# Hybrid sparse-attention layers, then modulated attention with product-key expert lookup

A Trainium2 kernel in raw Bass, and a series of changes to it. Each change is traced through the code, then its result is given.

The kernel first runs the attention of the context tokens, then a loop of `DEPTH` turns in which `first_block` works on `x` while `context_experts` gathers expert rows for the context, and last two layers of attention and experts on the latents. Each `Stage` collects steps for five `Lane` lists, one per engine, and plays them in one `Block`; `run` ends in `all_engine_barrier`, which also clears the stage's semaphores. A step increments its lane's semaphore by 1 and a DMA its `Count` by 16, and `waits` picks the counts that `play` turns into `wait_ge` calls. PSUM pairs and the gather slots of `context_experts` are handed round by `Turns`, which gives each taker the counts of the last readers. `Pace` estimates times at build time, to choose where the steps of `context_experts` fall among those of `first_block`.

## The inputs

The reference program's inputs, by name, type and shape:

~~~text
x: float32 [1, 256, 1024]
w_in: float32 [2, 1024, 3476]
b_if: float32 [2, 8]
conv_qk: float32 [2, 4, 1024]
m_norm: float32 [2, 512]
moba_qk_norm: float32 [2, 2, 64]
nsa_q_norm: float32 [2, 64]
nsa_k_norm: float32 [2, 3, 64]
cmp_pe: float32 [2, 2, 32, 64]
cmp_w1: float32 [2, 2, 2048, 128]
cmp_w2: float32 [2, 2, 128, 64]
w_out: float32 [2, 1024, 1024]
norm_mix: float32 [2, 1024]
norm_ffn: float32 [2, 1024]
w_ff1: float32 [2, 1024, 4096]
w_ff2: float32 [2, 4096, 1024]
c_2: float32 [1, 1024]
ctx_2: float32 [1, 256, 1024]
c_ctx_2: float32 [1024]
ada_w_2: float32 [2, 1024, 6144]
ada_b_2: float32 [2, 6144]
norm1_gain_2: float32 [2, 1024]
norm2_gain_2: float32 [2, 1024]
w_qkv_2: float32 [2, 1024, 1536]
q_norm_gain_2: float32 [2, 128]
k_norm_gain_2: float32 [2, 128]
w_o_2: float32 [2, 1024, 1024]
attn_sinks_2: float32 [1, 8]
peer_w_q_2: float32 [2, 1024, 2048]
peer_sub_keys_2: float32 [2, 2, 128, 128]
peer_u_2: float32 [2, 16384, 1024]
peer_v_2: float32 [2, 16384, 1024]
~~~

## The kernel

This version passes the check below. Parts that the changes do not touch are left out, as marked.

~~~python
from contextlib import ExitStack
import numpy as np
import concourse.bass as bass
from concourse import mybir
P = 128
F32 = mybir.dt.float32
U32 = mybir.dt.uint32
ALU = mybir.AluOpType
ACT = mybir.ActivationFunctionType
AX = mybir.AxisListType.X
D = 1024
KT = D // P
S = 256
NT = S // P
DEPTH = 2
EPS = 1e-6
NEG = -1e30
EXP_MAX = 80.0
MW, MH, MD = 512, 4, 128
HD = 64
NG = 22
IF0 = 4 * MW
NAT0 = IF0 + 2 * MH
NAT = NG * HD + 12
D_IN = NAT0 + NAT
D_FF = 4 * D
NC_CMP = S // 16 - 1
CMP_H = 128
H2, KV2, HD2 = 8, 2, 128
N_MOD = 6
PH, TOPK, NK = 8, 16, 128
NE = NK * NK
COLUMN_US, RECIP_US, SMALL_US, STEP_US = 4 / 2400, 1 / 240, 0.1, 0.1
DMA_BYTES_PER_US, DMA_START_US, DMA_LATENCY_US, GATHER_START_US = 3.6e5, 0.1, 2.0, 1.0
GAP_US = [2.4, 1.7]
GELU_C = 2.0 * float(np.sqrt(2.0 / np.pi))
CONST_COLS = {}
def constant_table():
# ... lines 39 to 55 left out
    col = np.tile(np.arange(64), S // 64).astype(np.float32)
# ... lines 57 to 61 left out
    parts["iota"] = np.tile(np.arange(TOPK), (P, 1))
# ... lines 63 to 73 left out
CONSTS = constant_table()
class Pace:
    def __init__(self):
        self.ends, self.bus = {}, 0.0
        self.gathered, self.gap = 0.0, GAP_US[0]
        self.beside, self.ready, self.inside = None, 0.0, False
    def put_beside(self, steps):
        self.beside, self.ready = steps, 0.0
    def advance(self, now):
# ... lines 83 to 90 left out
        self.inside = False
    def of(self, after):
        t = 0.0
        for a in after:
            if isinstance(a, list):
                t = max(t, self.of(a))
            elif a is not None:
                t = max(t, self.ends.get((id(a[0]), a[1]), 0.0))
        return t
    def step(self, lane, us, after, count):
        lane.clock = max(lane.clock, self.of(after)) + us
        self.ends[(id(count[0]), count[1])] = lane.clock + STEP_US
    def transfer(self, lane, us, after, count):
        start = max(lane.clock, self.of(after))
        lane.clock = start + DMA_START_US
        self.bus = max(self.bus, start + DMA_LATENCY_US) + us
        self.ends[(id(count[0]), count[1])] = self.bus
class Lane:
    def __init__(self, sem, pace=None):
        self.sem, self.n, self.steps, self.seen = sem, 0, [], {}
        self.pace, self.clock = pace, 0.0
    def waits(self, after):
        need = {}
        todo = list(after)
        while todo:
            a = todo.pop()
            if a is None:
                continue
            if isinstance(a, list):
                todo += a
                continue
            sem, v = a
            key = id(sem)
            if self.seen.get(key, 0) < v and (key not in need or need[key][1] < v):
                need[key] = (sem, v)
        for key, (_, v) in need.items():
            self.seen[key] = v
        return list(need.values())
    def do(self, fn, *after):
        if self.pace is not None:
            self.pace.advance(max(self.clock, self.pace.of(after)))
            self.pace.step(self, fn.__dict__.get("us", SMALL_US), after, (self.sem, self.n + 1))
        self.n += 1
        self.steps.append((fn, self.waits(after), self.sem, 1))
        return (self.sem, self.n)
    def dma(self, count, out, in_, *after, scattered=False):
        count.n += 16
        if self.pace is not None:
            self.pace.transfer(self, int(np.prod(in_.shape)) * 4 / DMA_BYTES_PER_US, after, (count.sem, count.n))
        self.steps.append((lambda e: e.dma_start(out, in_, allow_slow_non_contiguous=scattered), self.waits(after), count.sem, 16))
        return (count.sem, count.n)
    def play(self, e):
        for fn, waits, sem, by in self.steps:
            for s, v in waits:
                e.wait_ge(s, v)
            fn(e).then_inc(sem, by)
class Count:
    def __init__(self, sem):
        self.sem, self.n = sem, 0
class Turns:
    def __init__(self, bufs):
        self.bufs, self.free, self.i = bufs, [[] for _ in bufs], 0
    def take(self):
        i = self.i % len(self.bufs)
        self.i += 1
        free, self.free[i] = self.free[i], None
        assert free is not None, "a buffer is taken before its last reader is known"
        return i, self.bufs[i], free
    def done(self, i, *counts):
        self.free[i] = list(counts)
class Stage:
    def __init__(self, nc, sems, psum, pace=None):
        self.nc, self.sems, self.used, self.pace = nc, sems, 0, pace
        self.pe, self.dve, self.act, self.pool, self.sp = (Lane(self.sem(), pace) for _ in range(5))
        self.soft = []
        self.ps = Turns([psum[:, 2 * i:2 * i + 2, :] for i in range(4)])
    def sem(self):
        self.used += 1
        return self.sems[self.used - 1]
    def count(self):
        return Count(self.sem())
    def play_pool(self, e):
        self.pool.play(e)
        if self.soft:
            for c in self.soft:
                e.wait_ge(c.sem, c.n)
            e.dma_reset()
    def run(self):
        with self.nc.Block() as block:
            block.sync(lambda e: self.sp.play(e))
            block.scalar(lambda e: self.act.play(e))
            block.vector(lambda e: self.dve.play(e))
            block.gpsimd(self.play_pool)
            block.tensor(lambda e: self.pe.play(e))
        self.nc.all_engine_barrier(sems_to_clear=range(self.sems[0].num, self.sems[self.used - 1].num + 1))
class Stream:
    def __init__(self, st, ring, plan):
        self.st, self.ring, self.plan = st, ring, plan
        self.counts = [st.count() for _ in ring]
# ... lines 190 to 207 left out
    def take(self):
        self.at += 1
        return self.loaded[self.at - 1]
    def done(self, *counts):
        self.load(*counts)
def timed(fn, out, per_column=1 / 960):
    fn.us = int(np.prod(out.shape[1:])) * per_column + SMALL_US
    return fn
def mm_group(pairs):
    def fn(e):
        last = None
        for out, terms in pairs:
            for i, (a, b) in enumerate(terms):
                last = e.matmul(out, a, b, start=(i == 0), stop=(i == len(terms) - 1))
        return last
    fn.us = sum(len(terms) * int(np.prod(terms[0][1].shape[1:])) for _, terms in pairs) * COLUMN_US
    return fn
def turned(items, ident):
    def fn(e):
        last = None
        for out, a in items:
            last = e.transpose(out, a, ident[0:a.shape[0], 0:a.shape[0]])
        return last
    fn.us = len(items) * P * COLUMN_US
    return fn
def ts(out, a, s1, s2, op0, op1=None):
    if op1 is None:
        return timed(lambda e: e.tensor_scalar(out, a, s1, None, op0), out)
    return timed(lambda e: e.tensor_scalar(out, a, s1, s2, op0, op1), out)
def tt(out, a, b, op):
    return timed(lambda e: e.tensor_tensor(out, a, b, op), out)
def stt(out, a, s, b, op0, op1):
    return timed(lambda e: e.scalar_tensor_tensor(out=out, in0=a, scalar=s, in1=b, op0=op0, op1=op1), out)
def red(out, a, op, negate=False):
    if negate:
        return timed(lambda e: e.tensor_reduce(out, a, AX, op, negate=True), a)
    return timed(lambda e: e.tensor_reduce(out, a, AX, op), a)
def cp(out, a):
    return timed(lambda e: e.tensor_copy(out, a), out)
def af(out, a, func, bias=None, scale=1.0, acc=None):
    def fn(e):
        kw = {} if acc is None else {"accum_out": acc}
        if bias is not None:
            kw["bias"] = bias
        return e.activation(out, a, func, scale=scale, **kw)
    return timed(fn, out, 1 / 1400)
def recip(out, a):
    return timed(lambda e: e.reciprocal(out, a), out, RECIP_US)
def flat(ap, pattern, **kw):
    return ap.rearrange(pattern, **kw)
def wide(ap, shape, *axes):
    for a in axes:
        ap = ap.unsqueeze(a)
    return ap.to_broadcast(shape)
class Memory:
    def __init__(self, nc, ctx, prefix=""):
        self.nc, self.ctx, self.prefix = nc, ctx, prefix
    def __call__(self, name, shape, dt=F32):
        return self.ctx.enter_context(self.nc.sbuf_tensor(f"sb_{self.prefix}{name}", shape, dt))
def rms_scale(st, out, ss, width, n, m05, *after):
    a = st.dve.do(ts(out, ss, 1.0 / width, EPS, ALU.mult, ALU.add), *after)
    return st.pool.do(tt(out, out, m05, ALU.pow), a)
def sigmoid_of(st, out, a, *after):
    t = st.dve.do(ts(out, a, -EXP_MAX, None, ALU.max), *after)
    t = st.act.do(af(out, out, ACT.Exp, scale=-1.0), t)
    t = st.dve.do(ts(out, out, 1.0, None, ALU.add), t)
    return st.dve.do(recip(out, out), t)
def in_turn(steps, width):
    waiting, running = list(steps), []
    while waiting or running:
        while waiting and len(running) < width:
            running.append(waiting.pop(0))
        for g in list(running):
            try:
                next(g)
            except StopIteration:
                running.remove(g)
def first_block(st, sb, A, C, x, ring, l):
# ... lines 286 to 308 left out
    QN = arena[:, 0:3072].rearrange("p (t s d) -> p t s d", t=NT, d=HD)
    QT = arena[:, 3072:6144].rearrange("p (s n) -> p s n", n=S)
# ... lines 311 to 316 left out
    at_small = [0]
    def sm(n, rows=P):
        a = at_small[0]
        at_small[0] += n
        return small[0:rows, a:a + n]
# ... lines 322 to 346 left out
    def norm_to_T(gain_col, *after):
        ss, rs = sm(NT), sm(NT)
        a = [act.do(af(hn[:, t, :], x[:, t, :], ACT.Square, acc=ss[:, t:t + 1]), *after) for t in range(NT)]
        r = rms_scale(st, rs, ss, D, NT, C("m05")[:, 0:NT], a)
        ready = []
        for t in range(NT):
            b = dve.do(ts(hn[:, t, :], x[:, t, :], rs[:, t:t + 1], None, ALU.mult), r)
            i, ps, free = st.ps.take()
            c = pe.do(turned([(ps[:, k // 4, (k % 4) * P:(k % 4 + 1) * P], hn[:, t, k * P:(k + 1) * P]) for k in range(KT)], ident), b, free)
            d = dve.do(tt(hT[:, :, t * P:(t + 1) * P], flat(ps, "p b (k n) -> p (b k) n", k=4),
                          wide(cols[:, :, gain_col:gain_col + 1], [P, KT, P]), ALU.mult), c, have_cols)
            st.ps.done(i, d)
            ready.append(d)
        return ready
# ... lines 361 to 382 left out
    def natural(out, w, landed, c0, n, off=0):
        i, ps, free = st.ps.take()
        t = pe.do(mm_group([(ps[:, t, 0:n], [(hT[:, k, t * P:(t + 1) * P], w[:, k, c0:c0 + n]) for k in range(KT)])
                            for t in range(NT)]), landed, ready_h, free)
        return i, ps, t
# ... lines 388 to 508 left out
    for tl in range(NT):
# ... lines 510 to 516 left out
        u = dve.do(tt(rd, x1, sin, ALU.mult), slots)
        dve.do(tt(x1, ra, rb, ALU.subtract), u)
        roped = dve.do(tt(x2, rc, rd, ALU.add), u)
    have_QT = []
    for q in range(6):
        i, ps, free = st.ps.take()
        a = pe.do(turned([(ps[:, b, t * P:(t + 1) * P], QN[:, t, 4 * q + 2 * b:4 * q + 2 * b + 2, :].rearrange("p s d -> p (s d)"))
                          for b in range(2) for t in range(NT)], ident), roped, free)
        b = act.do(af(QT[:, 2 * q:2 * q + 2, :], ps[:, :, 0:S], ACT.Copy), a)
        st.ps.done(i, b)
        have_QT.append(b)
    cb5 = cb[:, :].rearrange("p (c j n) -> p c j n", c=2, j=16)
    for c in range(2):
        for half in range(2):
            r = slice(64 * half, 64 * half + 64)
            tok = QT[r, 10 + c, :].rearrange("p (n q) -> p q n", q=16)
            for g in range(2):
                cbs = dve.do(tt(cb5[r, c, 8 * g:8 * g + 8, :], tok[:, half::2, g:g + NC_CMP],
                                wide(peT[r, 16 * c + 8 * g:16 * c + 8 * g + 8], [64, 8, NC_CMP], 2), ALU.add), have_QT, have_pe)
    w, landed = ws.take()
    i, ps, free = st.ps.take()
    t = pe.do(mm_group([(ps[:, 0, 16 * c:16 * c + NC_CMP], [(w[:, c, j, :], cb5[:, c, j, :]) for j in range(16)]) for c in range(2)]), cbs, landed, free)
    hidden = t
    ws.done(t)
    gt = sm(24).rearrange("p (t g) -> p t g", t=NT)
    g1 = sigmoid_of(st, gt, N[:, :, NG * HD:NG * HD + 12], have_N)
    gate = lambda t, b: wide(gt[:, t, 4 * b:4 * b + 4], [P, 4, HD], 2)
    yn = lambda t: mix[:, t, 768:1024].rearrange("p (h d) -> p h d", h=4)
    half_of = lambda h: slice(64 * (h % 2), 64 * (h % 2) + 64)
    y_done = [None] * NT
    def compression(i, ps, t):
        hid = sm(32).rearrange("p (c n) -> p c n", c=2)[:, :, 0:NC_CMP]
        sg = sm(32).rearrange("p (c n) -> p c n", c=2)[:, :, 0:NC_CMP]
        t = act.do(af(hid, ps[:, 0, 0:32].rearrange("p (c n) -> p c n", c=2)[:, :, 0:NC_CMP], ACT.Copy), t)
        st.ps.done(i, t)
        yield
        t = sigmoid_of(st, sg, hid, t)
        t = dve.do(tt(hid, hid, sg, ALU.mult), t)
        yield
        i, ps, free = st.ps.take()
        t = pe.do(mm_group([(ps[0:NC_CMP, 0, c * HD:(c + 1) * HD], [(hid[:, c, :], cw2[:, c, :])]) for c in range(2)]), t, have_par, free)
        kv = sb["kv"]
        kcn, vcn, ksq = kv[0:NC_CMP, 0:HD], kv[0:NC_CMP, HD:2 * HD], kv[0:NC_CMP, 2 * HD:4 * HD]
        t = dve.do(cp(kv[0:NC_CMP, 0:2 * HD], ps[0:NC_CMP, 0, 0:2 * HD]), t)
        have_vc = t
        st.ps.done(i, t)
        kss = sm(1)[0:NC_CMP]
        t = dve.do(tt(ksq[:, 0:HD], kcn, kcn, ALU.mult), t)
        t = dve.do(red(kss, ksq[:, 0:HD], ALU.add), t)
# ... lines 566 to 615 left out
    def attend(f, q0, k0, v_of, t):
# ... lines 617 to 657 left out
        bufs.done(bi, e, y_done[t] if f else None)
        mixed.append(e)
    kinds = ((0, lambda h: 2 + h // 2, lambda h: 8 + h), (4, lambda h: 6, lambda h: 19), (4, lambda h: 7, lambda h: 21))
    in_turn([compression(i, ps, t)] + [attend(f, *kind, t) for f, kind in enumerate(kinds) for t in range(NT)], 4)
    ready = []
    for t in range(NT):
        i, ps, free = st.ps.take()
        c = pe.do(turned([(ps[:, k // 4, (k % 4) * P:(k % 4 + 1) * P], mix[:, t, k * P:(k + 1) * P]) for k in range(KT)], ident), mixed, free)
        d = dve.do(tt(hT[:, 0:4, t * P:(t + 1) * P], ps[:, 0, :].rearrange("p (k n) -> p k n", k=4),
                      wide(cols[:, 0:4, 6:7], [P, 4, P]), ALU.mult), c)
        d2 = act.do(af(hT[:, 4:8, t * P:(t + 1) * P], ps[:, 1, :].rearrange("p (k n) -> p k n", k=4), ACT.Copy), c)
        st.ps.done(i, d, d2)
        ready += [d, d2]
    ready_h = ready
    for c in range(2):
        w, landed = ws.take()
        i, ps, t = natural(None, w, landed, 0, 512)
        ws.done(t)
        xv = x[:, :, c * 512:(c + 1) * 512]
        added = dve.do(tt(xv, xv, ps[:, :, :], ALU.add), t, ready)
        st.ps.done(i, added)
    st.pace.gap = GAP_US[1]
    ready_h = norm_to_T(5, added)
    rl = Turns([attn[:, 0:1024], attn[:, 1024:2048]])
    squared = []
    for c in range(8):
        w, landed = ws.take()
        i, ps, free = st.ps.take()
        t = pe.do(mm_group([(ps[:, b // 2, (b % 2) * S:(b % 2 + 1) * S],
                             [(w[:, k, b * P:(b + 1) * P], hT[:, k, :]) for k in range(KT)]) for b in range(4)]), landed, ready_h, free)
        ws.done(t)
        ri, rbuf, rfree = rl.take()
        a = act.do(af(rbuf.rearrange("p (b n) -> p b n", b=2), ps[:, :, :], ACT.Relu), t, rfree)
        st.ps.done(i, a)
        b = dve.do(tt(uT[:, 4 * c:4 * c + 4, :].rearrange("p f n -> p (f n)"), rbuf, rbuf, ALU.mult), a)
        rl.done(ri, b)
        squared.append(b)
    (i0, p0, f0), (i1, p1, f1) = st.ps.take(), st.ps.take()
    acc = (p0, p1)
    for c in range(8):
        w, landed = ws.take()
        def fn(e, c=c, w=w):
            for f in range(4):
                for t in range(NT):
                    for half in range(2):
                        last = e.matmul(acc[t][:, half, :], uT[:, 4 * c + f, t * P:(t + 1) * P], w[:, f, half * 512:(half + 1) * 512],
                                        start=(c == 0 and f == 0), stop=(c == 7 and f == 3))
            return last
        fn.us = 4 * NT * D * COLUMN_US
        t = pe.do(fn, squared[c], landed, f0, f1)
        ws.done(t)
    for tl in range(NT):
        xv = x[:, tl, :].rearrange("p (b n) -> p b n", b=2)
        fin = dve.do(tt(xv, xv, acc[tl][:, :, :], ALU.add), t)
    return fin
def attention_block(st, sb, A, C, xs, kept, layer, part):
    pe, dve, act, pool, sp = st.pe, st.dve, st.act, st.pool, st.sp
    context, latents, last = part == "context", part == "latents", part == "last"
    ident, sel = C("ident"), C("sel").rearrange("p (h m) -> p h m", h=4)
    chunk = lambda w, c: (lambda slot: slot[:, :].rearrange("p (k n) -> p k n", k=KT),
                          w.rearrange("(k p) n -> p k n", p=P)[:, :, c * 512:(c + 1) * 512])
    ada, wqkv, wo, wq = A["ada_w_2"][layer], A["w_qkv_2"][layer], A["w_o_2"][layer], A["peer_w_q_2"][layer]
    ada_chunks = [chunk(ada, c) for c in range(12)] if not latents else []
    plan = ada_chunks[:6] + [chunk(wqkv, c) for c in range(3)] + [chunk(wo, c) for c in range(2)]
    plan += ada_chunks[6:] + [chunk(wq, c) for c in range(4)]
    q_tiles = [2, 3] if context else [0, 1]
    h_tiles = [0, 1, 2, 3] if last else q_tiles
    mod, H, hT, Y, QT, bufs, small = sb["mod"], sb["H"], sb["hT2"], sb["Y"], sb["QT2"], sb["bufs"], sb["small2"]
    used = [0]
    def sm(n):
        used[0] += n
        return small[:, used[0] - n:used[0]]
# ... lines 730 to 733 left out
    for j, name in enumerate(("norm1_gain_2", "norm2_gain_2")):
        act.dma(par, gains[:, j, :], A[name][layer:layer + 1, :].to_broadcast([P, D]))
    for j, name in enumerate(("q_norm_gain_2", "k_norm_gain_2")):
        act.dma(par, qkg[:, j, :], A[name][layer:layer + 1, :].to_broadcast([P, HD2]))
# ... lines 738 to 788 left out
    def norm_modulate(tiles, *after):
        ss, rs = sm(4), sm(4)
        a = [act.do(af(H[:, g, :], xs[g], ACT.Square, acc=ss[:, j:j + 1]), *after) for j, g in enumerate(tiles)]
        n = len(tiles)
        r = rms_scale(st, rs[:, 0:n], ss[:, 0:n], D, n, C("m05")[:, 0:n], a)
        ready = []
        for j, g in enumerate(tiles):
            t = dve.do(stt(H[:, g, :], xs[g], rs[:, j:j + 1], mod[:, g // 2, 1, :], ALU.mult, ALU.mult), r, made)
            t = dve.do(tt(H[:, g, :], H[:, g, :], mod[:, g // 2, 0, :], ALU.add), t)
            ready.append(transpose_H(g, t))
        return ready
# ... lines 800 to 805 left out
    def project(w, landed, tiles, after):
        i, ps, free = st.ps.take()
        t = pe.do(mm_group([(ps[:, j, :], [(hT[:, k, g * P:(g + 1) * P], w[:, k, :]) for k in range(KT)])
                            for j, g in enumerate(tiles)]), landed, after, free)
        return i, ps, t
# ... lines 811 to 932 left out
    for c in range(2):
        w, landed = ws.take()
        for g in q_tiles[::2]:
            i, ps, t = project(w, landed, (g, g + 1), ready)
            bi, buf, bfree = prod.take()
            gate = mod[:, g // 2, 2:3, c * 512:(c + 1) * 512].to_broadcast([P, 2, 512])
            e = dve.do(tt(buf, ps[:, :, :], gate, ALU.mult), t, made, bfree)
            st.ps.done(i, e)
            for j in range(2):
                xv = xs[g + j][:, c * 512:(c + 1) * 512]
                e = dve.do(tt(xv, xv, buf[:, j, :], ALU.add), e)
            prod.done(bi, e)
            res.append(e)
        ws.done(t)
    made = []
    modulation(6, 1, [1] if context else [0], res, joined)
    ready = norm_modulate(q_tiles, res)
    SC = sb["SC"]
    n, first = len(q_tiles) * P, q_tiles[0]
    rt = sb["rt"]
    def first_routes():
        for f_ in range(2 if not context else 0):
            yield from routing_steps(st, rt, C, SC[:, f_, :], (dve.sem, dve.n), rt["idx"][:, f_, :], rt["g"][:, f_, :])
    routes = first_routes()
    qb = Turns([sb["bufs3"][:, 0:512], sb["bufs3"][:, 512:1024], sb["bufs3"][:, 1024:1536]])
    qb.free = [all_done] * 3
    for c in range(4):
        w, landed = ws.take()
        for b in range(4):
            blk = 4 * c + b
            i, ps, free = st.ps.take()
            t = pe.do(mm_group([(ps[:, 0, 0:n], [(w[:, k, b * P:(b + 1) * P], hT[:, k, first * P:first * P + n]) for k in range(KT)])]), landed, ready, free)
            bi, buf, bfree = qb.take()
            e = act.do(af(buf[:, 0:n], ps[:, 0, 0:n], ACT.Copy), t, bfree)
            s_ = pe.do(mm_group([(ps[:, 1, j * P:(j + 1) * P], [(buf[:, j * P:(j + 1) * P], sub[:, 2 + blk % 2, :])]) for j in range(len(q_tiles))]), e, have_sub)
            qb.done(bi, s_)
            f = dve.do(cp(SC[:, :, :].rearrange("p (g h) n -> p g h n", h=PH)[:, :, blk // 2, (blk % 2) * P:(blk % 2 + 1) * P],
                          ps[:, 1, 0:n].rearrange("p (g n) -> p g n", n=P)), s_, have_QT, all_done, kv_spilled)
            st.ps.done(i, e, f)
            for _ in range(5 if c > 0 and not context else 0):
                next(routes, None)
        ws.done(t)
    for _ in routes:
        pass
    if not context:
        dve.do(lambda e: e.memset(sb["PO"][:, :, :], 0.0), all_done)
        return
    mods_spilled = [(count.sem, count.n) for _, count in mrows.bufs]
    for name, src in (("H", H[:, 2:4, :]), ("xc", sb["xc"][:, :, :]), ("SC", SC[:, :, :].rearrange("p (g h) n -> p g (h n)", h=PH))):
        t = sp.dma(spill, kept[name].rearrange("t p n -> p t n"), src, f, ready, res)
    sp.do(lambda e: e.nop(), t, mods_spilled)
def run_through(steps):
    while True:
        try:
            next(steps)
        except StopIteration as end:
            return end.value
def routing(*arguments):
    return run_through(routing_steps(*arguments))
def routing_steps(queue, rt, C, scores, after, idx, g):
    dve, act = queue.dve, queue.act
    v, ix, cand, cand2, tv, tp, abu, abf, ixf, eq, pick = (rt[n] for n in ("v", "ix", "cand", "cand2", "tv", "tp", "abu", "abf", "ixf", "eq", "pick"))
    def top16(vals, idxs, a, b, t):
        x = dve.do(lambda e: e.max(vals[:, 0:8], a), t)
        yield
        dve.do(lambda e: e.max_index(idxs[:, 0:8], vals[:, 0:8], a), x)
        yield
        x = dve.do(lambda e: e.match_replace(b, vals[:, 0:8], a, -3.0e38), x)
        yield
        x = dve.do(lambda e: e.max(vals[:, 8:16], b), x)
        yield
        return dve.do(lambda e: e.max_index(idxs[:, 8:16], vals[:, 8:16], b), x)
    t = after
    for half in range(2):
        t = yield from top16(v[:, half, :], ix[:, half, :], scores[:, half * NK:(half + 1) * NK], cand2[:, 0:NK], t)
    copied = t
    sums = cand[:, :].rearrange("p (a b) -> p a b", a=TOPK)
    t = dve.do(tt(sums, wide(v[:, 0, :], [P, TOPK, TOPK], 2), wide(v[:, 1, :], [P, TOPK, TOPK], 1), ALU.add), t)
    yield
    t = yield from top16(tv, tp, cand, cand2, t)
    yield
    m = dve.do(ts(rt["nm"], tv[:, 0:1], -1.0, None, ALU.mult), t)
    ex = act.do(af(rt["ex"], tv, ACT.Exp, bias=rt["nm"], acc=rt["z"]), m)
    dve.do(lambda e: e.tensor_scalar(abu[:, 0, :], tp, 4, None, ALU.logical_shift_right), t)
    t = dve.do(lambda e: e.tensor_scalar(abu[:, 1, :], tp, TOPK - 1, None, ALU.bitwise_and), t)
    yield
    t = dve.do(cp(abf, abu), t)
    t2 = dve.do(cp(ixf, ix), copied)
    iota = C("iota")
    for half in range(2):
        q = dve.do(tt(eq[:, half], wide(abf[:, half, :], [P, TOPK, TOPK], 2), wide(iota, [P, TOPK, TOPK], 1), ALU.is_equal), t)
        yield
        q = dve.do(tt(eq[:, half], eq[:, half], wide(ixf[:, half, :], [P, TOPK, TOPK], 1), ALU.mult), q, t2)
    t = dve.do(red(pick.rearrange("p a k -> p (a k)"), eq.rearrange("p a k j -> p (a k) j"), ALU.add), q)
    made = dve.do(stt(idx, pick[:, 0, :], float(NK), pick[:, 1, :], ALU.mult, ALU.add), t)
    yield
    r = dve.do(recip(rt["z"], rt["z"]), ex)
    dve.do(ts(g, rt["ex"], rt["z"], None, ALU.mult), r)
    return made
ALL = 1 << 20
class LoopLane(Lane):
    def waits(self, after):
        flatten, todo = [], list(after)
        while todo:
            a = todo.pop(0)
            if isinstance(a, list):
                todo = a + todo
            elif a is not None:
                flatten.append(a)
        best = {}
        for a in flatten:
            key = (id(a[0]), len(a) == 3)
            if self.seen.get(key, 0) < a[1] and (key not in best or best[key][1] < a[1]):
                best[key] = a
        now = {key[0] for key in [*self.seen, *best] if not key[1]}
        best = {key: a for key, a in best.items() if not (key[1] and key[0] in now)}
        for key, a in best.items():
            self.seen[key] = a[1]
        return list(best.values())
    def play_turn(self, e, f, per_turn, go):
        for fn, waits, sem, by in self.steps:
            values = [e.to_reg(f * per_turn[id(w[0])][0] + min(w[1], per_turn[id(w[0])][0])
                             + (per_turn[id(w[0])][1] if len(w) == 2 else 0)) for w in waits]
            if waits:
                e.wait_ge(go, 1)
            for w, v in zip(waits, values):
                e.wait_ge(w[0], v)
            fn(e).then_inc(sem, by)
def weights(*arguments):
    return run_through(weights_steps(*arguments))
def weights_steps(st, rt, g, *after):
# ... lines 1064 to 1075 left out
    return dve.do(tt(w, w, g, ALU.mult), t)
def gather_row(ring_slot, tab, idx, k, layer):
    return lambda e: e.indirect_dma_start(out=ring_slot, out_offset=None, in_=tab,
                                          in_offset=bass.IndirectOffsetOnAxis(ap=idx[:, k:k + 1], axis=0),
                                          element_offset=layer * NE * D)
def dot_with(slot, h, out):
    return lambda e: e.scalar_tensor_tensor(out=slot, in0=slot, scalar=1.0, in1=h(), op0=ALU.mult, op1=ALU.mult, accum_out=out)
def context_experts(st, ex, A, C, kept, l):
    dve, act, pool, sp, rt = st.dve, st.act, st.pool, st.sp, ex["rt"]
    H, PO, SC = ex["H"], ex["PO"], ex["SC"].rearrange("p (h n) -> p h n", h=PH)
    u_tab, v_tab = (A[n].rearrange("l e d -> (l e) d") for n in ("peer_u_2", "peer_v_2"))
    slots = Turns([(ring, st.count()) for ring in ex["ring"]])
    st.soft += [c for _, c in slots.bufs]
    par = st.count()
    at = lambda name: kept[name][bass.DynSlice(l, 1)].rearrange("o p n -> (o p) n")
    act.dma(par, H, at("H"))
    have = act.dma(par, SC, at("SC"))
    cleared = dve.do(lambda e: e.memset(PO, 0.0))
    idx, g = (lambda f: rt["idx"][:, f % 3, :]), (lambda f: rt["g"][:, f % 3, :])
    routed, weighed, added = {}, {}, [cleared]
    waiting = []
    pace = st.pace
    def gather(tab, f, k, use):
        i, (buf, count), free = slots.take()
        after = [routed[f], free]
        pace.gathered = max(pool.clock, pace.of(after), pace.gathered + pace.gap)
        yield pace.gathered
        count.n += 16
        pool.clock += GATHER_START_US
        pace.transfer(pool, P * D * 4 / DMA_BYTES_PER_US, after, (count.sem, count.n))
        pool.steps.append((gather_row(buf, tab, idx(f), k, 0), pool.waits(after), count.sem, 16))
        landed = (count.sem, count.n)
        def used():
            yield pace.of([landed])
            slots.done(i, use(buf, k, landed))
        waiting.append(used())
        while len(waiting) > len(slots.bufs) - 3:
            yield from waiting.pop(0)
    def dot(buf, k, landed):
        return dve.do(timed(dot_with(buf, lambda: H, rt["dots"][:, k:k + 1]), buf), landed, have)
    def add(f):
        def fn(buf, k, landed):
            added[0] = dve.do(stt(PO, buf, rt["w"][:, k:k + 1], PO, ALU.mult, ALU.add), landed, weighed[f], added[0])
            return added[0]
        return fn
    def weigh(f):
        steps = weights_steps(st, rt, g(f), (dve.sem, dve.n))
        weighed[f] = yield from steps
    def route(f):
        steps = routing_steps(st, rt, C, SC[:, f, :], have, idx(f), g(f))
# ... lines 1126 to 1134 left out
    for k in range(TOPK):
        yield from gather(u_tab, 0, k, dot)
    waiting.append(weigh(0))
    for f in range(PH):
        steps = route(f + 2) if f + 2 < PH else iter(())
        for k in range(TOPK):
            if f + 1 < PH:
                yield from gather(u_tab, f + 1, k, dot)
            yield from gather(v_tab, f, k, add(f))
            if k >= TOPK // 2:
                for _ in range(3 if k < TOPK - 1 else 1 << 10):
                    ready = next(steps, None)
                    if ready is None:
                        break
                    yield ready
        if f + 1 < PH:
            waiting.append(weigh(f + 1))
    for steps in waiting:
        yield from steps
    out = st.count()
    t = sp.dma(out, at("PO"), PO, (dve.sem, dve.n))
    sp.do(lambda e: e.nop(), t)
def first_dots(st, sb, A, layer):
    rt, ring = sb["rt"], sb["gring"]
    u_tab = A["peer_u_2"].rearrange("l e d -> (l e) d")
    for k in range(TOPK):
        c = st.count()
        c.n = 16
        st.soft.append(c)
        st.pool.steps.append((gather_row(ring[:, k, :], u_tab, rt["idx"][:, 0, :], k, layer), [], c.sem, 16))
    st.dve.do(lambda e: e.memset(sb["psum"][:, 0:2, :], 0.0))
    for k in range(TOPK):
        st.dve.do(dot_with(ring[:, k, :], lambda: sb["H"][:, 0, :], rt["dots"][:, k:k + 1]), (st.soft[k].sem, 16))
def experts(nc, st, sb, A, C, layer, tiles):
    rt, ring, H, PO, SC = sb["rt"], sb["gring"], sb["H"], sb["PO"], sb["SC"]
    u_tab, v_tab = (A[n].rearrange("l e d -> (l e) d") for n in ("peer_u_2", "peer_v_2"))
    st.dve, st.act, st.pe, st.pool = (LoopLane(x.sem) for x in (st.dve, st.act, st.pe, st.pool))
    dve, act, pe, pool = st.dve, st.act, st.pe, st.pool
    go = st.sem()
    NS = TOPK // 2
    u_slot, v_slot = [ring[:, j, :] for j in range(NS)], [ring[:, NS + j, :] for j in range(NS)]
    u_in, v_in = [st.count() for _ in range(NS)], [st.count() for _ in range(NS)]
    acc = sb["psum"][:, 0:2, :]
    cur = {}
    at_tile = lambda buf, g: buf[:, bass.DynSlice(cur[g], 1), :].rearrange("p o n -> p (o n)")
    as_acc = lambda ap: ap.rearrange("p (b n) -> p b n", b=2)
    def add(k):
        def fn(e):
            for half in range(2):
                last = e.matmul(acc[:, half, :], rt["diag"][:, k, :], v_slot[k % NS][:, half * 512:(half + 1) * 512],
                                start=(k == 0), stop=(k == TOPK - 1))
            return last
        return fn
    size = {}
    for part in range(2):
# ... lines 1190 to 1215 left out
        for k in range(TOPK):
# ... lines 1217 to 1221 left out
            ):
                count.n += 16
                pool.steps.append((fn, pool.waits(after), count.sem, 16))
    per_turn = {id(x.sem): (x.n, x.n) for x in (dve, act, pe, pool)}
    per_turn |= {id(s.sem): (s.n, 0) for s in u_in + v_in}
# ... lines 1227 to 1254 left out
ROUTE = (("v", 32), ("ix", 32), ("cand", 256), ("cand2", 256), ("tv", 16), ("tp", 16), ("abu", 32), ("abf", 32), ("ixf", 32), ("eq", 512), ("pick", 32),
         ("nm", 1), ("z", 1), ("ex", 16), ("idx", 48), ("g", 48), ("dots", 16), ("w", 16), ("z1", 16), ("z2", 16))
ROUTE_COLS = sum(n for _, n in ROUTE)
def routing_buffers(buf):
# ... lines 1259 to 1267 left out
    return rt
def second_block_memory(mem, x, psum):
    sb = {"psum": psum}
    for name, shape in (("mod", [P, 2, 3, D]), ("H", [P, 4, D]), ("gring", [P, TOPK, D]), ("scores", [P, 11264]),
                        ("work", [P, 4608]), ("xc", [P, NT, D]), ("small2", [P, 128]), ("gains", [P, 2, D]),
                        ("crow", [8, 2, P]), ("qkg", [P, 2, HD2]), ("sub", [P, 4, P]), ("sink", [P, H2])):
        sb[name] = mem(name, shape)
    gflat = flat(sb["gring"][:, :, :], "p k n -> p (k n)")
    sb["ring"] = [gflat[:, 4096 * i:4096 * (i + 1)] for i in range(3)]
    sb["hT2"] = gflat[:, 12288:16384].rearrange("p (k n) -> p k n", k=KT)
    big, work = sb["scores"], sb["work"]
    sb["Y"] = big[:, 0:6144].rearrange("p (g n) -> p g n", g=4)
    sb["QT2"] = big[:, 6144:11264].rearrange("p (h n) -> p h n", h=10)
    at = NT * PH * 2 * NK
    sb["SC"] = big[:, 0:at].rearrange("p (f n) -> p f n", n=2 * NK)
    routes = big[:, at:at + ROUTE_COLS + 2 * NK + 2 * TOPK]
    at = 11264 - 2560
    sb["brow"] = big[0:2, at:at + 1536].rearrange("p (j n) -> p j n", j=3)
    sb["mrow"] = big[0:2, at + 1536:at + 2560].rearrange("p (j n) -> p j n", j=2)
    sb["bufs"], sb["bufs3"] = work[:, 0:3072], work[:, 3072:4608]
    sb["PO"] = work[:, 0:2 * D].rearrange("p (g n) -> p g n", g=NT)
    rt = routing_buffers(routes)
    rt["diag"] = flat(sb["gains"][:, :, :], "p a n -> p (a n)").rearrange("p (k n) -> p k n", k=TOPK)
    rt["scores"] = routes[:, ROUTE_COLS:ROUTE_COLS + 2 * NK]
    rt["v_idx"] = routes[:, ROUTE_COLS + 2 * NK:].rearrange("p (a k) -> p a k", a=2).bitcast(U32)
    sb["rt"] = rt
    return sb, [x[:, 0, :], x[:, 1, :], sb["xc"][:, 0, :], sb["xc"][:, 1, :]]
def build(nc, A, out, upto=99):
    with ExitStack() as ctx:
        mem = Memory(nc, ctx)
        sems = [ctx.enter_context(nc.semaphore(f"count{i}")) for i in range(44)]
        psum = ctx.enter_context(nc.psum_tensor("psum", [P, 8, 512], F32))
        consts = mem("consts", [P, CONSTS.shape[1]])
        C = lambda name: consts[:, CONST_COLS[name][0]:CONST_COLS[name][0] + CONST_COLS[name][1]]
        x = mem("x", [P, NT, D])
        kept = {name: nc.dram_tensor(f"kept_{name}", shape, F32).ap() for name, shape in (
            ("mod", (2, N_MOD, D)), ("kT", (P, KV2 * S)), ("v", (P, 2 * KV2 * HD2)), ("H", (2, P, D)), ("xc", (2, P, D)),
            ("SC", (2, P, PH * 2 * NK)), ("PO", (2, P, D)))}
        with ExitStack() as block_memory:
            sb, xs = second_block_memory(Memory(nc, block_memory, "c_"), x, psum)
            st = Stage(nc, sems, psum)
            c = st.count()
            t = st.sp.dma(c, consts[:, :], A["consts"])
            t = st.act.dma(c, sb["xc"][:, :, :], A["ctx_2"].rearrange("o (t p) d -> p (o t) d", p=P))
            st.sp.do(lambda e: e.nop(), t)
            st.run()
            st = Stage(nc, sems, psum)
            loaded = st.sp.dma(st.count(), x[:, :, :], A["x"].rearrange("o (t p) d -> p (o t) d", p=P))
            attention_block(st, sb, A, C, xs, kept, 0, "context")
            st.sp.do(lambda e: e.nop(), loaded)
            st.run()
        with ExitStack() as block_memory:
            m1 = Memory(nc, block_memory)
            sb = {}
            for name, shape in (("hn", [P, NT, D]), ("hT", [P, KT, S]), ("arena", [P, 8192]), ("N", [P, NT, NAT]), ("sq", [P, NT * NG * HD]),
                                ("attn", [P, 6144]), ("small", [P, 640]), ("pe_rows", [32, P]), ("g6", [P, 6, HD]),
                                ("cw2", [P, 2, HD]), ("cols", [P, KT, 8]), ("kv", [16, 4 * HD])):
                sb[name] = m1(name, shape)
            ring = [m1(f"ring{i}", [P, 4096]) for i in range(2)]
            ex = {name: m1(f"ex_{name}", [P, n])[:, :] for name, n in (("H", D), ("PO", D), ("SC", PH * 2 * NK))}
            ex["ring"] = [m1(f"ex_ring{i}", [P, D])[:, :] for i in range(8)]
            ex["rt"] = routing_buffers(m1("ex_route", [P, ROUTE_COLS]))
            with nc.Fori(0, DEPTH) as l:
                st = Stage(nc, sems, psum, Pace())
                st.pace.put_beside(context_experts(st, ex, A, C, kept, l))
                first_block(st, sb, A, C, x, ring, l)
                st.pace.advance(float("inf"))
                st.run()
        if upto == 1:
            st = Stage(nc, sems, psum)
            c = st.count()
            t = st.sp.dma(c, out.rearrange("o (t p) d -> p (o t) d", p=P), x[:, :, :])
            st.sp.do(lambda e: e.nop(), t)
            st.run()
            return
        with ExitStack() as block_memory:
            sb, xs = second_block_memory(Memory(nc, block_memory, "l_"), x, psum)
            for layer in range(DEPTH):
                st = Stage(nc, sems, psum)
                attention_block(st, sb, A, C, xs, kept, layer, "last" if layer == DEPTH - 1 else "latents")
                st.run()
                if upto == 2 + 2 * layer:
                    break
                st = Stage(nc, sems, psum)
                first_dots(st, sb, A, layer)
                st.run()
                experts(nc, Stage(nc, sems, psum), sb, A, C, layer, NT)
                st = Stage(nc, sems, psum)
                for g in range(NT):
                    t = st.dve.do(tt(sb["PO"][:, g, :], sb["PO"][:, g, :], sb["mod"][:, 0, 2, :], ALU.mult))
                    t = st.dve.do(tt(xs[g], xs[g], sb["PO"][:, g, :], ALU.add), t)
                st.run()
                if upto == 3 + 2 * layer:
                    break
            st = Stage(nc, sems, psum)
            c = st.count()
            t = st.sp.dma(c, out.rearrange("o (t p) d -> p (o t) d", p=P), x[:, :, :])
            if upto < 99:
                t = st.sp.dma(c, A["dbg"].rearrange("(t p) d -> p t d", p=P), sb["xc"][:, :, :])
            st.sp.do(lambda e: e.nop(), t)
            st.run()
INPUTS = ["x", "w_in", "b_if", "conv_qk", "m_norm", "moba_qk_norm", "nsa_q_norm", "nsa_k_norm", "cmp_pe", "cmp_w1", "cmp_w2", "w_out",
          "norm_mix", "norm_ffn", "w_ff1", "w_ff2", "c_2", "ctx_2", "c_ctx_2", "ada_w_2", "ada_b_2", "norm1_gain_2", "norm2_gain_2",
          "w_qkv_2", "q_norm_gain_2", "k_norm_gain_2", "w_o_2", "attn_sinks_2", "peer_w_q_2", "peer_sub_keys_2", "peer_u_2", "peer_v_2"]
def kernel(**inputs):
    import concourse.bacc as bacc
    from concourse.bass_utils import run_bass_kernel_spmd
    nc = bacc.Bacc("TRN2", target_bir_lowering=False, num_devices=1)
    arrays = {name: np.ascontiguousarray(inputs[name]) for name in INPUTS}
    arrays["consts"] = CONSTS
    A = {name: nc.dram_tensor(f"in_{name}", a.shape, F32, kind="ExternalInput").ap() for name, a in arrays.items()}
    out = nc.dram_tensor("out", (1, S, D), F32, kind="ExternalOutput").ap()
# ... lines 1380 to 1383 left out
~~~

## The check

Each version is built for the chip and then run in the instruction-level simulator with its race detector on. The run must end, and the outputs must be finite and agree with the reference within bounds. A version can fail by a data race (a PSUM bank conflict among them), a semaphore race, a deadlock, NaN or inf, wrong values, a read of memory that it has not written, or a refusal by the build. The simulator fills memory that was never written with NaN and refuses most reads of bytes that still belong to an earlier tile.

## Change 1, to the kernel above

~~~diff
--- before.py
+++ after.py
@@ -676,7 +676,6 @@
         xv = x[:, :, c * 512:(c + 1) * 512]
         added = dve.do(tt(xv, xv, ps[:, :, :], ALU.add), t, ready)
         st.ps.done(i, added)
-    st.pace.gap = GAP_US[1]
     ready_h = norm_to_T(5, added)
     rl = Turns([attn[:, 0:1024], attn[:, 1024:2048]])
     squared = []
@@ -949,11 +948,6 @@
     ready = norm_modulate(q_tiles, res)
     SC = sb["SC"]
     n, first = len(q_tiles) * P, q_tiles[0]
-    rt = sb["rt"]
-    def first_routes():
-        for f_ in range(2 if not context else 0):
-            yield from routing_steps(st, rt, C, SC[:, f_, :], (dve.sem, dve.n), rt["idx"][:, f_, :], rt["g"][:, f_, :])
-    routes = first_routes()
     qb = Turns([sb["bufs3"][:, 0:512], sb["bufs3"][:, 512:1024], sb["bufs3"][:, 1024:1536]])
     qb.free = [all_done] * 3
     for c in range(4):
@@ -969,11 +963,7 @@
             f = dve.do(cp(SC[:, :, :].rearrange("p (g h) n -> p g h n", h=PH)[:, :, blk // 2, (blk % 2) * P:(blk % 2 + 1) * P],
                           ps[:, 1, 0:n].rearrange("p (g n) -> p g n", n=P)), s_, have_QT, all_done, kv_spilled)
             st.ps.done(i, e, f)
-            for _ in range(5 if c > 0 and not context else 0):
-                next(routes, None)
         ws.done(t)
-    for _ in routes:
-        pass
     if not context:
         dve.do(lambda e: e.memset(sb["PO"][:, :, :], 0.0), all_done)
         return
@@ -1154,15 +1144,18 @@
     out = st.count()
     t = sp.dma(out, at("PO"), PO, (dve.sem, dve.n))
     sp.do(lambda e: e.nop(), t)
-def first_dots(st, sb, A, layer):
-    rt, ring = sb["rt"], sb["gring"]
+def first_head(st, sb, A, C, layer):
+    rt, ring, SC = sb["rt"], sb["gring"], sb["SC"]
     u_tab = A["peer_u_2"].rearrange("l e d -> (l e) d")
+    made = routing(st, rt, C, SC[:, 0, :], None, rt["idx"][:, 0, :], rt["g"][:, 0, :])
     for k in range(TOPK):
         c = st.count()
         c.n = 16
         st.soft.append(c)
-        st.pool.steps.append((gather_row(ring[:, k, :], u_tab, rt["idx"][:, 0, :], k, layer), [], c.sem, 16))
+        st.pool.steps.append((gather_row(ring[:, k, :], u_tab, rt["idx"][:, 0, :], k, layer), st.pool.waits([made]), c.sem, 16))
+    last = (st.dve.sem, st.dve.n)
     st.dve.do(lambda e: e.memset(sb["psum"][:, 0:2, :], 0.0))
+    routing(st, rt, C, SC[:, 1, :], last, rt["idx"][:, 1, :], rt["g"][:, 1, :])
     for k in range(TOPK):
         st.dve.do(dot_with(ring[:, k, :], lambda: sb["H"][:, 0, :], rt["dots"][:, k:k + 1]), (st.soft[k].sem, 16))
 def experts(nc, st, sb, A, C, layer, tiles):
@@ -1300,6 +1293,12 @@
         consts = mem("consts", [P, CONSTS.shape[1]])
         C = lambda name: consts[:, CONST_COLS[name][0]:CONST_COLS[name][0] + CONST_COLS[name][1]]
         x = mem("x", [P, NT, D])
+        st = Stage(nc, sems, psum)
+        c = st.count()
+        st.sp.dma(c, consts[:, :], A["consts"])
+        t = st.sp.dma(c, x[:, :, :], A["x"].rearrange("o (t p) d -> p (o t) d", p=P))
+        st.sp.do(lambda e: e.nop(), t)
+        st.run()
         kept = {name: nc.dram_tensor(f"kept_{name}", shape, F32).ap() for name, shape in (
             ("mod", (2, N_MOD, D)), ("kT", (P, KV2 * S)), ("v", (P, 2 * KV2 * HD2)), ("H", (2, P, D)), ("xc", (2, P, D)),
             ("SC", (2, P, PH * 2 * NK)), ("PO", (2, P, D)))}
@@ -1307,14 +1306,11 @@
             sb, xs = second_block_memory(Memory(nc, block_memory, "c_"), x, psum)
             st = Stage(nc, sems, psum)
             c = st.count()
-            t = st.sp.dma(c, consts[:, :], A["consts"])
-            t = st.act.dma(c, sb["xc"][:, :, :], A["ctx_2"].rearrange("o (t p) d -> p (o t) d", p=P))
+            t = st.sp.dma(c, sb["xc"][:, :, :], A["ctx_2"].rearrange("o (t p) d -> p (o t) d", p=P))
             st.sp.do(lambda e: e.nop(), t)
             st.run()
             st = Stage(nc, sems, psum)
-            loaded = st.sp.dma(st.count(), x[:, :, :], A["x"].rearrange("o (t p) d -> p (o t) d", p=P))
             attention_block(st, sb, A, C, xs, kept, 0, "context")
-            st.sp.do(lambda e: e.nop(), loaded)
             st.run()
         with ExitStack() as block_memory:
             m1 = Memory(nc, block_memory)
@@ -1349,7 +1345,7 @@
                 if upto == 2 + 2 * layer:
                     break
                 st = Stage(nc, sems, psum)
-                first_dots(st, sb, A, layer)
+                first_head(st, sb, A, C, layer)
                 st.run()
                 experts(nc, Stage(nc, sems, psum), sb, A, C, layer, NT)
                 st = Stage(nc, sems, psum)
~~~

This change moves routing of heads 0 and 1 from `attention_block` into a new `first_head`, loads `consts` and `x` in a stage of their own, and removes the `GAP_US[1]` switch. Two things are to be checked: whether the second `routing` overwrites the shared `rt` buffers only after the first has finished with them, and whether every gather in `first_head` runs after `rt["idx"][:, 0, :]` is written.

`first_head` calls the first `routing` with `None`, because `SC` was written in the stage before, which ended in `all_engine_barrier`. That routing's final `dve` step is `ts(g, rt["ex"], rt["z"], None, ALU.mult)`, behind a `recip` that waits for ACT's `ex`. `last` is read before `dve` gets another step and is that step's count. The second routing's first `e.max` carries `last`. The Trainium skill (PSUM — Partial Sum Buffer) states that VectorE's queue is strict FIFO, so `last` covers all earlier `dve` steps. ACT's second `Exp` waits for `m`, a still later count. The shared `rt` buffers are finished with, and the second routing's results go to `idx[:, 1, :]` and `g[:, 1, :]`.

`made` is the count of the `stt` that writes `rt["idx"][:, 0, :]`. `st.pool.waits([made])` puts a wait before the first gather and records it in `seen`; the other 15 gathers follow on the same sequencer, behind that wait.

In the new load stage two DMAs share `c`, and `t` asks for 32, every increment of both, before the barrier. Without the gap switch `gather` yields other times, and its waits come from `[routed[f], free]` as before.

Verdict: it passes the check.

Result: the version passed the check.

## Change 2, on top of change 1

~~~diff
--- before.py
+++ after.py
@@ -538,6 +538,59 @@
     t = pe.do(mm_group([(ps[:, 0, 16 * c:16 * c + NC_CMP], [(w[:, c, j, :], cb5[:, c, j, :]) for j in range(16)]) for c in range(2)]), cbs, landed, free)
     hidden = t
     ws.done(t)
+    hid = sm(32).rearrange("p (c n) -> p c n", c=2)[:, :, 0:NC_CMP]
+    sg = sm(32).rearrange("p (c n) -> p c n", c=2)[:, :, 0:NC_CMP]
+    t = act.do(af(hid, ps[:, 0, 0:32].rearrange("p (c n) -> p c n", c=2)[:, :, 0:NC_CMP], ACT.Copy), t)
+    st.ps.done(i, t)
+    t = sigmoid_of(st, sg, hid, t)
+    t = dve.do(tt(hid, hid, sg, ALU.mult), t)
+    i, ps, free = st.ps.take()
+    t = pe.do(mm_group([(ps[0:NC_CMP, 0, c * HD:(c + 1) * HD], [(hid[:, c, :], cw2[:, c, :])]) for c in range(2)]), t, have_par, free)
+    kv = sb["kv"]
+    kcn, vcn, ksq = kv[0:NC_CMP, 0:HD], kv[0:NC_CMP, HD:2 * HD], kv[0:NC_CMP, 2 * HD:4 * HD]
+    t = dve.do(cp(kv[0:NC_CMP, 0:2 * HD], ps[0:NC_CMP, 0, 0:2 * HD]), t)
+    have_vc = t
+    st.ps.done(i, t)
+    kss = sm(1)[0:NC_CMP]
+    t = dve.do(tt(ksq[:, 0:HD], kcn, kcn, ALU.mult), t)
+    t = dve.do(red(kss, ksq[:, 0:HD], ALU.add), t)
+    t = rms_scale(st, kss, kss, HD, 1, C("m05")[0:NC_CMP, 0:1], t)
+    t = dve.do(stt(ksq[:, 0:HD], kcn, kss, g6[0:NC_CMP, 3, :], ALU.mult, ALU.mult), t)
+    t = dve.do(cp(ksq[:, HD:2 * HD], ksq[:, 0:HD]), t)
+    i, ps, free = st.ps.take()
+    t = pe.do(turned([(ps[:, 0, 0:NC_CMP], ksq)], ident), t, free)
+    kcT = sm(16)
+    t = dve.do(cp(kcT[:, 0:NC_CMP], ps[:, 0, 0:NC_CMP]), t)
+    st.ps.done(i, t)
+    half_of = lambda h: slice(64 * (h % 2), 64 * (h % 2) + 64)
+    i, ps, free = st.ps.take()
+    sc = ps[:, :, 0:64].rearrange("p b (t j n) -> p b t j n", t=NT, j=2)
+    t = pe.do(mm_group([(sc[:, h % 2, t, h // 2, 0:NC_CMP], [(QT[half_of(h), 8 + h // 2, t * P:(t + 1) * P], kcT[half_of(h), 0:NC_CMP])])
+                        for t in range(NT) for h in range(4)]), t, have_QT, free)
+    pcb = sm(8 * NC_CMP)
+    pc5 = pcb.rearrange("p (b t j n) -> p b t j n", b=2, t=NT, j=2)
+    pc3 = pcb.rearrange("p (g n) -> p g n", g=8)
+    per_t = lambda name: wide(C(name).rearrange("p (t n) -> p t n", t=NT), [P, NT, 2, NC_CMP], 2)
+    s1 = dve.do(tt(pc5[:, 0], sc[:, 0, :, :, 0:NC_CMP], per_t("cmp_add"), ALU.add), t)
+    t = dve.do(tt(pc5[:, 1], sc[:, 1, :, :, 0:NC_CMP], per_t("cmp_add"), ALU.add), t)
+    st.ps.done(i, t)
+    cm, cs = sm(8), sm(8)
+    t = dve.do(red(cm, pc3, ALU.max), t)
+    t = dve.do(tt(pc3, pc3, wide(cm, [P, 8, NC_CMP], 2), ALU.subtract), t)
+    t = act.do(af(pcb, pcb, ACT.Exp), t)
+    t = dve.do(red(cs, pc3, ALU.add), t)
+    t = dve.do(recip(cs, cs), t)
+    t = dve.do(tt(pc3, pc3, wide(cs, [P, 8, NC_CMP], 2), ALU.mult), t)
+    t1 = dve.do(tt(pc5[:, 0], pc5[:, 0], per_t("cmp_on"), ALU.mult), t)
+    t = dve.do(tt(pc5[:, 1], pc5[:, 1], per_t("cmp_on"), ALU.mult), t)
+    i, ps, free = st.ps.take()
+    t = pe.do(turned([(ps[0:NC_CMP, g // 4, (g % 4) * P:(g % 4 + 1) * P], pc3[:, g, :]) for g in range(8)], ident), t, free)
+    pcT = sq[0:NC_CMP, 0:1024]
+    t = act.do(af(pcT.rearrange("p (b n) -> p b n", b=2), ps[0:NC_CMP, :, :], ACT.Copy), t, slots)
+    st.ps.done(i, t)
+    i, ps, free = st.ps.take()
+    t = pe.do(mm_group([(ps[:, 0, (4 * tl + 2 * j + b) * HD:(4 * tl + 2 * j + b + 1) * HD],
+                         [(pcT[:, (4 * b + 2 * tl + j) * P:(4 * b + 2 * tl + j + 1) * P], vcn)]) for b in range(2) for tl in range(NT) for j in range(2)]), t, have_vc, free)
     gt = sm(24).rearrange("p (t g) -> p t g", t=NT)
     g1 = sigmoid_of(st, gt, N[:, :, NG * HD:NG * HD + 12], have_N)
     gate = lambda t, b: wide(gt[:, t, 4 * b:4 * b + 4], [P, 4, HD], 2)
@@ -676,6 +729,7 @@
         xv = x[:, :, c * 512:(c + 1) * 512]
         added = dve.do(tt(xv, xv, ps[:, :, :], ALU.add), t, ready)
         st.ps.done(i, added)
+    st.pace.gap = GAP_US[1]
     ready_h = norm_to_T(5, added)
     rl = Turns([attn[:, 0:1024], attn[:, 1024:2048]])
     squared = []
~~~

This change writes compression-branch steps inline in `first_block` ahead of the gates, keeps the later `compression` call, and sets `st.pace.gap` to `GAP_US[1]`. Two things are to be checked: whether the `i`, `ps` and `t` passed to `compression` denote the hidden product that it copies into `hid`, and whether all slices that `sm` hands out fit in the 640 columns of `small`.

The hidden product writes columns `16 * c:16 * c + NC_CMP` of its PSUM pair, and `i`, `ps` and `t` name that pair. The inline steps copy it into their own `hid`, release it with `st.ps.done(i, t)`, and then rebind `i, ps, free` at each further `st.ps.take()`. The last binding is the pair of the product of `pcT` with `vcn`, which fills columns 0 to 511 of bank 0. The gate lines leave these names alone, so `compression(i, ps, t)` receives that pair.

Its first step copies `ps[:, 0, 0:32]`, 15 of each 16 columns, as the hidden layer. Those columns hold the first 32 of the 64 output features at `tl`, `j` and `b` of 0, with query tokens on the partitions. The sigmoid product and `cw2` are applied to them, and `kcn` and `vcn` in `kv` are overwritten with the result.

The inline calls of `sm` take 32 + 32 + 1 + 16 + 120 + 8 + 8 = 217 columns of `small`. `at_small` only advances, so the two `hid` slices are different columns; their place does not mend their contents. The total against 640 cannot be summed from the printed lines, and the failure does not need an overrun. Every copied column was written, so the compressed keys and values are finite and wrong.

Verdict: it gives wrong values.

Result: the version gave wrong values.

~~~text
output 0 (1, 256, 1024): relative error 8.647e-01 (under 2e-2 is asked for); farthest at (0, 143, 172): 19.68905258178711 for -22.152856826782227
~~~

## Change 3, on top of change 1

~~~diff
--- before.py
+++ after.py
@@ -676,6 +676,7 @@
         xv = x[:, :, c * 512:(c + 1) * 512]
         added = dve.do(tt(xv, xv, ps[:, :, :], ALU.add), t, ready)
         st.ps.done(i, added)
+    st.pace.gap = GAP_US[1]
     ready_h = norm_to_T(5, added)
     rl = Turns([attn[:, 0:1024], attn[:, 1024:2048]])
     squared = []
@@ -1088,8 +1089,7 @@
     def gather(tab, f, k, use):
         i, (buf, count), free = slots.take()
         after = [routed[f], free]
-        pace.gathered = max(pool.clock, pace.of(after), pace.gathered + pace.gap)
-        yield pace.gathered
+        yield max(pool.clock, pace.of(after))
         count.n += 16
         pool.clock += GATHER_START_US
         pace.transfer(pool, P * D * 4 / DMA_BYTES_PER_US, after, (count.sem, count.n))
~~~

This change sets `st.pace.gap` to `GAP_US[1]` in `first_block`, and makes `gather` yield a time from `pool.clock` and its dependencies alone, without `pace.gathered` or the gap. Two things are to be checked: whether each gather still waits for `routed[f]` and the last read of its `ex["ring"]` slot, and whether every wait in the new `pool` and `dve` order can be satisfied.

`after = [routed[f], free]` is still built and still goes to `pool.waits(after)`; the change touches the yielded time and no wait. `free` is the `dve` count that `slots.done(i, use(buf, k, landed))` stored, and that dot or add is the last reader of the buffer. The 256 gathers share eight slots, 32 each, and every slot has its own count. A slot's next gather waits for a reader that itself waited for `landed`, so one gather at a time raises that count. The Trainium skill (DMA: Bandwidth & Descriptors) says that the full 16 then means the data has landed. At most five entries stay in `waiting` after a gather, so the assertion in `take` also holds.

`do` and `dma` return a count as they append the step that raises it, and `gather` appends its DMA before it queues `used()`. Every wait thus names a step emitted earlier. Each lane plays its list in order, so the earliest emitted step not yet done always has its waits met. A different interleaving of `pool` and `dve` keeps this property, and no circle can form.

Verdict: it passes the check.

Result: the version passed the check.

## Change 4, on top of change 1

~~~diff
--- before.py
+++ after.py
@@ -676,6 +676,7 @@
         xv = x[:, :, c * 512:(c + 1) * 512]
         added = dve.do(tt(xv, xv, ps[:, :, :], ALU.add), t, ready)
         st.ps.done(i, added)
+    st.pace.gap = GAP_US[1]
     ready_h = norm_to_T(5, added)
     rl = Turns([attn[:, 0:1024], attn[:, 1024:2048]])
     squared = []
~~~

This change sets `st.pace.gap` to `GAP_US[1]` in `first_block`, just before the second `norm_to_T`, so later gathers of `context_experts` are spaced by that value. Two things are to be checked: whether every wait in the resulting `dve` and `pool` order is on a count that earlier steps can reach, and whether each gather still waits for `routed[f]` and its slot's last reader.

`do` appends a step and returns `(self.sem, self.n)`, the value that this step brings the semaphore to. A gather appends its DMA, which adds 16, before `used()` can hand `landed` to `dve`. A wait is built from a pair already returned or from the present count of a lane or slot, so it points back in the order of emission, whichever generator the step came from. The lanes play in that same order, so the earliest unfinished step always finds its counts reached. The gap alters where steps of `context_experts` are placed and cannot turn a wait forward.

`gather` passes `[routed[f], free]` to `pool.waits(after)`, and `pace.gap` is absent from both. `free` is the `dve` count of the slot's last reader.

The index buffer has three turns, `f % 3`, and `route(f + 2)` reuses that of head `f - 1`. It is first stepped at `k` of 8 in turn `f`, after 18 gathers of that turn. At most five entries are open, so every gather of head `f - 1` has its use on `dve`, behind `landed`, ahead of the new write.

Verdict: it passes the check.

Result: the version passed the check.
